# A change to a kernel

A Trainium2 kernel in raw Bass. Each change is traced through the code before it is run; then its result is given, and at the end why.

## The inputs

From the reference program:

~~~python
D_MODEL = 1024
BATCH = 1
SEQ = 256
DEPTH = 2
N_A_LAYERS = DEPTH // 2
N_B_LAYERS = DEPTH - N_A_LAYERS
N_META = 16
EPS = 1e-6
NEG_INF = -1e30
D_FF = 2816
GLA_HEADS = 4
GLA_DK = D_MODEL // 2 // GLA_HEADS
GLA_DV = D_MODEL // GLA_HEADS
GLA_QK = GLA_HEADS * GLA_DK
GLA_V = GLA_HEADS * GLA_DV
GLA_RANK = 16
GLA_TAU = 16.0
GLA_IN = 2 * GLA_QK + 2 * GLA_V + GLA_RANK
CHUNK = 64
N_Q_HEADS = 16
N_KV_HEADS = 4
HEAD_DIM = 64
GROUP = N_Q_HEADS // N_KV_HEADS
WINDOW = 128
ROT_DIM = HEAD_DIM // 4
ROPE_THETA = 500000.0
DEPTH_2 = 1
HG_HEADS = 4
HG_DK = 128
HG_DV = 128
HG_KEY_WIDTH = HG_HEADS * HG_DK
HG_WIDTH = HG_HEADS * HG_DV
HG_CHUNK = 64
MB_HEADS = 8
MB_DH = 64
MB_WIDTH = MB_HEADS * MB_DH
MB_BLOCK = 256
MB_TOPK = 3
MB_QCHUNK = 16
REL_BUCKETS = 32
REL_MAX_DIST = 128
N_GROUPS = 4
EXPERTS_PER_GROUP = 8
N_EXPERTS = N_GROUPS * EXPERTS_PER_GROUP
TOP_K = 2
EXPERT_HIDDEN = 512
MOE_BLOCK = 128
DN_ALPHA = (2.0 * DEPTH_2) ** 0.25
DN_BETA = (8.0 * DEPTH_2) ** -0.25
def setup_inputs(seed=0):
    out = dict(first_inputs(seed))
    for name, value in second_inputs(seed + 1).items():
        if name != "x":
            out[name + "_2"] = value
    return out
def setup_inputs(seed=0):
    import zlib
    import numpy as np
    out = dict(_drawn_inputs(seed))
    spreads = {}
    factors = {'gla_norm': 2.706,
     'kv_norm': 3.182,
     'swa_sinks': 8.0,
     'b_in_2': 8.0,
     'lb_logits_2': 7.995,
     'hg_norm_g_2': 3.565,
     'rel_bias_2': 3.22,
     'b_group_2': 38.335,
     'b_expert_2': 24.197,
     'ln2_b_2': 2.809}
    for name, (base, spread) in spreads.items():
        noise = np.random.default_rng([zlib.crc32(name.encode()), seed]).standard_normal(out[name].shape)
        drawn = base * np.exp(spread * noise) if base else spread * noise
        out[name] = __import__('jax').numpy.asarray(drawn.astype(out[name].dtype))
    for name, factor in factors.items():
        out[name] = (out[name] * factor).astype(out[name].dtype)
    return out
~~~

## The kernel

This version passes the check below. Parts that the changes do not touch are left out, as marked.

~~~python
from contextlib import ExitStack
import numpy as np
import concourse.bass as bass
from concourse import mybir
F32 = mybir.dt.float32
F32R = mybir.dt.float32r
I32 = mybir.dt.int32
U32 = mybir.dt.uint32
ALU = mybir.AluOpType
ACT = mybir.ActivationFunctionType
AX = mybir.AxisListType.X
P = 128
D = 1024
KT = D // P
SEQ = 256
META = 16
TA = SEQ + META
FF = 2816
FT = FF // P
EPS = 1e-6
LN_EPS = 1e-5
GH, GDK, GDV, CH = 4, 128, 256, 64
RANK = 16
NEG = -1e30
ALPHA = float(2.0 ** 0.25)
NE, EH = 32, 512
ARENA = 19008
SLOTS = 64
MAXB = NE + 2 * SEQ // SLOTS
RAW = 2
PARTS = 4
UNIT = 2 * KT * P
OUT_UNIT = FT * P
HALF = OUT_UNIT // 2
EXP_UNITS = 6
C_COLS = {}
# ... lines 37 to 40 left out
NC_COLS = sum(n for _, n in C_COLS.values())
LEVELS = [64, 32, 16, 8, 4, 2, 1, 0]
P_COLS = {}
# ... lines 44 to 47 left out
NP_COLS = sum(n for _, n in P_COLS.values())
# ... lines 49 to 88 left out
    def __init__(self):
        self.n = 0
    def take(self, n):
        first, self.n = self.n, self.n + n
        return first
class Tiles:
    def __init__(self, uses, banks, n):
        self.banks, self.base = banks, {b: uses[b] for b in banks}
        for i in range(n):
            uses[banks[i % len(banks)]] += 1
    def at(self, i, it=0, body=0):
        b = self.banks[i % len(self.banks)]
        return b, self.base[b] + i // len(self.banks) + it * (body // len(self.banks))
def two_blocks(nc, xT, w_units, w_out_units, w_gate_up, w_down, table, levels, params, rows, out):
    ctx = ExitStack()
    with ctx:
        def sb(name, shape, dt=F32):
            return ctx.enter_context(nc.sbuf_tensor(name, shape, dt))
        def sem(name):
            return ctx.enter_context(nc.semaphore(name))
# ... lines 109 to 119 left out
        small = sb("small", [P, 320])
        cst = sb("cst", [P, NC_COLS])
        par = sb("par", [P, NP_COLS])
        halfg = sb("halfg", [P, 96])
# ... lines 124 to 126 left out
        with before_moe as early:
            def eb(name, shape, dt=F32):
                return early.enter_context(nc.sbuf_tensor(name, shape, dt))
# ... lines 130 to 132 left out
            with ExitStack() as ffn_only:
                hid_hi = ffn_only.enter_context(nc.sbuf_tensor("hid_hi", [P, FT * TA], F32R))
                hid_lo = ffn_only.enter_context(nc.sbuf_tensor("hid_lo", [P, FT * TA], F32R))
# ... lines 136 to 139 left out
        ps = [ctx.enter_context(nc.psum_tensor(f"ps{b}", [P, 512], F32)) for b in range(8)]
        ln1_rows = nc.dram_tensor("ln1_rows", [1, 2 * D], F32, kind="Internal").ap()
        bias_rows = nc.dram_tensor("bias_rows", [8, P * 384], F32, kind="Internal").ap()
        def C(name, a=0, b=None, parts=slice(0, P)):
            at, n = C_COLS[name]
            return cst[parts, at + a:at + (n if b is None else b)]
        def W(name, a=0, b=None, parts=slice(0, P)):
            at, n = P_COLS[name]
            return par[parts, at + a:at + (n if b is None else b)]
        def gain(g, m, table=par):
            at = P_COLS["gains"][0] if table is par else 0
            return table[:, at + g * KT + m:at + g * KT + m + 1]
        place = [0]
        def room(n):
            at = place[0]
            place[0] += n
            assert place[0] <= ARENA, place[0]
            return arena[:, at:at + n]
        w_route = hw[:, 0:KT * 36]
        R_SUM, R_BIAS, LN_STATS, LN_MV = slice(110, 146), slice(146, 182), 184, 208
        LN_RS, LN_STD, LN_NEG, LN_SHIFT = slice(212, 214), slice(214, 216), slice(216, 218), slice(218, 220)
        m_lg, m_lb = zg[:, 0:D], zg[:, D:2 * D]
        def tile(buf, m, t, w=TA):
            return buf[:, m * w:m * w + t]
# ... lines 164 to 201 left out
        def moe_room(n):
            at = place[0]
            place[0] += n
            assert place[0] <= moe.shape[1], place[0]
            return moe[:, at:at + n]
# ... lines 207 to 221 left out
        m_t = moe_room(6 * P)
        m_zero = moe_room(P)
        m_xT = moe_room(KT * P)
        m_h = moe_room(256)
# ... lines 226 to 264 left out
        MAIN = [0, 1, 2, 3]
        G_INDEX = {0: 0, 1: 2, 2: 3, 3: 5}
        plan = {}
        def ffn_plan(n):
            plan[f"in{n}"] = (units.take(FT), Tiles(uses, MAIN, 2 * FT))
            plan[f"out{n}"] = (units.take(KT), Tiles(uses, MAIN, KT))
        def tiles(name, banks, n):
            plan[name] = Tiles(uses, banks, n)
# ... lines 273 to 311 left out
        SECTIONS = ["z", "hq", "ga", "gb", "hgate", "mq", "mk", "hi", "mv"]
# ... lines 313 to 329 left out
        N_UNITS = units.n
        tiles("e_gather", [4], 1)
        tiles("e_gather_2", [5], 1)
        E_BASE = {b: uses[b] for b in range(4, 8)}
# ... lines 334 to 336 left out
        for key, val in plan.items():
# ... lines 338 to 349 left out
            else:
                runs.append((0, row, first, n))
                row += n
        is_out = [False] * N_UNITS
        for kind, _, first, n in runs:
            for u in range(first, first + n):
                is_out[u] = bool(kind)
        def half_size(u):
            return HALF if is_out[u] else UNIT // 2
        def raw_slot(u, a, n):
            return raw[:, (u % RAW) * OUT_UNIT + a:(u % RAW) * OUT_UNIT + a + n]
        def part(w, c, a, n):
            return w[:, (c % PARTS) * HALF + a:(c % PARTS) * HALF + a + n]
        @block.sync
        def _(sp):
            sp.dma_start(h[:, :], xT).then_inc(x_in, 16)
            sp.dma_start(par[:, :], params).then_inc(params_in, 16)
            def load(kind, row, u, it=0):
                n = OUT_UNIT if kind else UNIT
                src = (w_out_units if kind else w_units)[bass.ds(row + RAW * it, 1), :, :]
                if not isinstance(it, int) or u >= RAW:
                    sp.wait_ge(lo_made, 2 * (u - RAW) + 2 + 2 * RAW * it)
                sp.dma_start(raw_slot(u, 0, n), src.rearrange("a p n -> (a p) n")).then_inc(landed[u % RAW], 16)
            for kind, row, first, n in runs:
# ... lines 374 to 376 left out
                if head:
                    sp.dma_start(cst[:, :], table).then_inc(consts_in, 16)
                row, first, n = row + head, first + head, n - head
                with sp.Fori(0, n // RAW) as it:
# ... lines 381 to 384 left out
            def load_expert(e, slot, wait=None):
                for i in range(EXP_UNITS):
                    if wait is not None:
                        sp.wait_ge(exp_begun, wait + i)
                    if i < 4:
                        src = w_gate_up[bass.ds(e, 1), 2 * P * i:2 * P * (i + 1), :]
                    else:
                        src = w_down[bass.ds(e, 1), 2 * P * (i - 4):2 * P * (i - 3), :]
                    at = slot * EXP_UNITS + i
                    sp.dma_start(ring[:, at * UNIT:(at + 1) * UNIT],
                                 src.rearrange("a (p k) n -> p (a k n)", k=2)).then_inc(e_landed[at], 16)
# ... lines 396 to 442 left out
        def _(pe):
            def mm(out_ap, lhsT, rhs, start, stop):
                return nc.tensor.matmul(out_ap, lhsT, rhs, start=start, stop=stop, skip_group_check=True)
            def turn(out_ap, in_ap):
                k = in_ap.shape[0]
                return nc.tensor.transpose(out_ap, in_ap, C("ident", 0, k, slice(0, k)))
            def free(t):
                if not isinstance(t[1], int) or t[1] > 0:
                    pe.wait_ge(evac[t[0]], t[1])
                return ps[t[0]]
            def taken(t):
                pe.wait_ge(evac[t[0]], t[1] + 1)
            def arrive(u, j, it=0):
                c = 2 * u + j
                pe.wait_ge(lo_made, c + 1 + 2 * RAW * it)
                return c
            def three(out_ap, hi, lo, moving_hi, moving_lo, start, stop):
                first = mm(out_ap, hi, moving_hi, start, False)
                mm(out_ap, hi, moving_lo, False, False)
                return first, mm(out_ap, lo, moving_hi, False, stop)
            def project_as_made(u, T, i, src, w, x_base):
                ts = [T.at(i), T.at(i + 1)]
# ... lines 465 to 513 left out
            def stat_begin(n, w):
                t = plan[f"stat{n}"].at(0)
                bank = free(t)
                pe.wait_ge(sq_used, 7 * (n // 2 + 1))
                mm(bank[:, 0:w], C("ones"), acc[:, 0:w], True, False)
            def stat_end(n, w):
                t = plan[f"stat{n}"].at(0)
                pe.wait_ge(sq_made, 8 * (n // 2 + 1))
                mm(ps[t[0]][:, 0:w], C("ones"), sq[:, 1, 0:w], False, True).then_inc(full[t[0]], 1)
                for _ in range(6):
                    mm(ps[6][:, 0:w], C("ones"), C("cos", 0, w), True, True)
            def stat(n, w, columns=False):
                t = plan[f"stat{n}"].at(0)
                pe.wait_ge(sums_made, n // 2 + 1)
                bank = free(t)
                for i in range(2):
                    m = mm(bank[:, 0:w], C("ones"), tile(zg, i, w), i == 0, i == 1)
                if columns:
                    for s, (a, size) in enumerate(((0, P), (P, P), (SEQ, META))):
                        for i in range(2):
                            m = mm(bank[0:size, 300 + s:301 + s], zg[:, i * TA + a:i * TA + a + size],
                                   C("ones", 0, 1), i == 0, i == 1)
                m.then_inc(full[t[0]], 1)
            X, HID = (x_hi, x_lo), (hid_hi, hid_lo)
# ... lines 538 to 565 left out
            def first_stat():
                pe.wait_ge(consts_in, 16)
                pe.wait_ge(params_in, 16)
                stat(0, TA)
                for i in range(8):
                    t = plan["bias"].at(i)
                    bank = free(t)
                    mm(bank[:, 0:384], W("rel_bias", i, i + 1, slice(0, 32)).to_broadcast([32, P]),
                       C("onehot", 0, 384, slice(0, 32)), True, True).then_inc(full[t[0]], 1)
# ... lines 575 to 621 left out
            for i in range(GH):
                taken(plan["kwT"].at(i))
                T = plan["kv"]
# ... lines 625 to 633 left out
            for i in range(GH):
                taken(plan["att"].at(i))
                taken(plan["kv"].at(3 * i + 2))
                for half in range(2):
                    t = plan["o"].at(2 * i + half)
                    bank = free(t)
                    c0 = i * GDV + half * P
                    mm(bank[:, 0:P], g_v[:, c0:c0 + P], g_att[:, i * TA:i * TA + P], True, False)
                    mm(bank[:, P:2 * P], g_v[:, D + c0:D + c0 + P], g_att[:, i * TA + P:i * TA + 2 * P], False, False)
                    mm(bank[:, SEQ:TA], g_vm[0:META, c0:c0 + P], g_att[0:META, i * TA + SEQ:(i + 1) * TA], False, False)
                    for c in range(4):
                        st = g_s[:, (i * 4 + c) * GDV + half * P:(i * 4 + c) * GDV + (half + 1) * P]
                        m = mm(bank[:, c * CH:(c + 1) * CH], st, g_q[:, i * TA + c * CH:i * TA + (c + 1) * CH],
                               False, c == 3)
                    m.then_inc(full[t[0]], 1)
            for i in range(GH):
                taken(plan["o"].at(2 * i + 1))
                t = plan["gst"].at(i)
                bank = free(t)
                mm(bank[:, 0:TA], C("ones"), tile(g_sq, 2 * i, TA), True, False)
                mm(bank[:, 0:TA], C("ones"), tile(g_sq, 2 * i + 1, TA), False, True).then_inc(full[t[0]], 1)
            u0, T = plan["gout"]
            for j in range(4):
                project(u0 + j, T, 2 * j, X, TA, x_base=None if j else 16,
                        between=(lambda: stat_begin(3, TA)) if j == 3 else None)
            stat_end(3, TA)
            ffn(1, 24, TA, lambda: stat(4, TA))
            u0, T = plan["ks"]
            project(u0, T, 0, HID, TA, x_base=32)
            u0, T = plan["vs"]
            project_tokens(u0, T, 0, HID, ((0, P), (P, P), (SEQ, META)), lambda: stat(6, TA, True))
            for i in range(2):
                taken(plan["ks"][1].at(i))
                t = plan["krot"].at(i)
                bank = free(t)
                mm(bank[:, 0:TA], C("rot"), tile(s_kraw, i, TA), True, True).then_inc(full[t[0]], 1)
            ffn(2, 40, SEQ)
            u0, T = plan["sq"]
            def rotate(j):
                for i in (2 * j, 2 * j + 1):
                    taken(plan["sq"][1].at(i))
                    t = plan["qrot"].at(i)
                    bank = free(t)
                    mm(bank[:, 0:SEQ], C("rot"), s_q[:, i * SEQ:(i + 1) * SEQ], True, True).then_inc(full[t[0]], 1)
            for j in range(4):
                project(u0 + j, T, 2 * j, X, SEQ, x_base=None if j else 48,
                        between=(lambda: stat(8, SEQ)) if j == 1 else None)
                if j:
                    rotate(j - 1)
            rotate(3)
            def attend(names, groups, first, pb, pitch, pT, q_of, k_of, v_of, segs, done, lag=0):
                S, TT, V = (plan[x] for x in names)
                def scores(g):
                    done(g)
                    for u in range(4):
                        n, b = divmod(u, 2)
                        t = S.at(4 * g + u)
                        bank = free(t)
                        hs = slice(64 * b, 64 * b + 64)
                        for at, size, key in segs(n):
                            m = mm(bank[:, at:at + size], q_of(g, hs, n), k_of(g, hs, key, size), True, True)
                        m.then_inc(full[t[0]], 1)
                def outputs(g):
                    t = V.at(g)
                    bank = free(t)
                    for u in range(4):
                        n, b = divmod(u, 2)
                        taken(TT.at(4 * g + u))
                        ss = segs(n)
                        for s, (at, size, key) in enumerate(ss):
                            a = (g % (1 + lag) * 4 + u) * 384 + s * P
                            m = mm(bank[64 * b:64 * b + 64, n * P:(n + 1) * P], v_of(g, b, key, size),
                                   pT[0:size, a:a + P], s == 0, s == len(ss) - 1)
                    m.then_inc(full[t[0]], 1)
                scores(0)
                for g in range(groups):
                    if g + 1 < groups:
                        scores(g + 1)
                    for u in range(4):
                        n, b = divmod(u, 2)
                        t = TT.at(4 * g + u)
                        bank = free(t)
                        pe.wait_ge(p_ready, first + 4 * g + u + 1)
                        for s, (at, size, key) in enumerate(segs(n)):
                            a = ((g % 2) * 4 + u) * pitch + at
                            p = pb[:, a:a + size]
                            m = turn(bank[0:size, s * P:(s + 1) * P], p)
                        m.then_inc(full[t[0]], 1)
                    if g >= lag:
                        outputs(g - lag)
                if lag:
                    outputs(groups - 1)
            swa_segs = (((0, P, 0), (P, META, SEQ)), ((0, P, 0), (P, P, P), (SEQ, META, SEQ)))
            attend(("ss", "sT", "sv"), 8, 0, a_p, TA, a_pT,
                   lambda g, hs, n: s_q[hs, g * SEQ + n * P:g * SEQ + (n + 1) * P],
                   lambda g, hs, key, size: kT[hs, g // 4, key:key + size],
                   lambda g, b, key, size: vs[0:size, key // P, (2 * (g // 4) + b) * 64:(2 * (g // 4) + b) * 64 + 64],
                   lambda n: swa_segs[n],
                   lambda g: pe.wait_ge(q_roped, g + 1), lag=1)
            u0, T = plan["sout"]
            for j in range(4):
                project(u0 + j, T, 2 * j, X, SEQ, x_base=None if j else 56,
                        between=(lambda: stat_begin(9, SEQ)) if j == 3 else None)
            stat_end(9, SEQ)
            ffn(3, 64, SEQ, lambda: stat(10, SEQ))
            def level(n):
                if n == 0:
                    taken(plan["hq"][1].at(3))
                if LEVELS[n]:
                    pe.wait_ge(lvl_ready, n + 1)
                for p in range(2):
                    t = plan["lvl"].at(2 * n + p)
                    bank = free(t)
                    for i in range(4):
                        a = i * SEQ + p * P
                        left, right = (b_qk, b_qk) if LEVELS[n] else (b_kf, b_q)
                        m = mm(bank[:, i * P:(i + 1) * P], left[:, a:a + P], right[:, a:a + P], True, True)
                    m.then_inc(full[t[0]], 1)
            def section(name, js=None):
                u0, T = plan[name]
                for j in js if js is not None else range(4 if name in ("ga", "gb") else 2):
                    project(u0 + j, T, 2 * j, X, SEQ, x_base=72 if (name, j) == ("z", 0) else None)
            section("z")
            section("hq")
            for j in range(4):
                section("ga", [j])
                if j >= 2:
                    level(j - 2)
            for j in range(4):
                section("gb", [j])
                level(j + 2)
            for j in range(2):
                section("hgate", [j])
                level(j + 6)
            section("mq")
            section("mk")
            pe.wait_ge(lvl_ready, len(LEVELS))
            t = plan["cross"].at(0)
            bank = free(t)
            for i in range(4):
                m = mm(bank[:, i * P:(i + 1) * P], b_qk[:, i * SEQ:i * SEQ + P], b_qk[:, i * SEQ + P:(i + 1) * SEQ], True, True)
            m.then_inc(full[t[0]], 1)
            for name in ("hi", "mv"):
                u0, T = plan[name]
                for j in range(2):
                    project_tokens(u0 + j, T, 2 * j, X, ((0, P), (P, P)))
            taken(plan["cross"].at(0))
            taken(plan["hi"][1].at(3))
            for i in range(4):
                t = plan["ho"].at(i)
                bank = free(t)
                v0, v1 = b_v[:, i * P:(i + 1) * P], b_v[:, 512 + i * P:512 + (i + 1) * P]
                mm(bank[:, 0:P], v0, b_att[:, i * P:(i + 1) * P], True, False)
                mm(bank[:, P:SEQ], v1, b_att[:, 512 + i * P:512 + (i + 1) * P], False, False)
                mm(bank[:, P:SEQ], v0, b_att[:, 1024 + i * P:1024 + (i + 1) * P], False, True).then_inc(full[t[0]], 1)
            for i in range(4):
                taken(plan["ho"].at(i))
                t = plan["hst"].at(i)
                bank = free(t)
                mm(bank[:, 0:SEQ], C("ones"), b_sq[:, i * SEQ:(i + 1) * SEQ], True, True).then_inc(full[t[0]], 1)
            moba_segs = (((0, P, 0),), ((0, P, 0), (P, P, P)))
            def moba_ready(g):
                if g == 0:
                    taken(plan["mk"][1].at(3))
                    taken(plan["mv"][1].at(3))
            attend(("bs", "bT", "bv"), 4, 32, b_p, SEQ, b_pT,
                   lambda g, hs, n: b_mq[hs, g * SEQ + n * P:g * SEQ + (n + 1) * P],
                   lambda g, hs, key, size: b_mk[hs, g * SEQ + key:g * SEQ + key + size],
                   lambda g, b, key, size: b_mv[0:size, key // P * 512 + (2 * g + b) * 64:key // P * 512 + (2 * g + b) * 64 + 64],
                   lambda n: moba_segs[n], moba_ready)
            for name, at in (("pa", 0), ("pb", 4)):
                u0, T = plan[name]
                for j in range(2):
                    project(u0 + j, T, 4 * j, X, SEQ, kt=4, n_tiles=4, at=at, x_base=None if j else 80 + at)
            u0, T = plan["wo"]
            t_route = plan["route"].at(0)
            def tokens(m):
                taken(T.at(m))
                x_tiles = [plan["xtok"].at(2 * p + m // 4) for p in range(2)]
                if m == 0:
                    free(t_route)
                for p in range(2):
                    if m % 4 == 0:
                        free(x_tiles[p])
                    xs = h[:, m * TA + p * P:m * TA + (p + 1) * P]
                    x = turn(ps[x_tiles[p][0]][:, m % 4 * P:(m % 4 + 1) * P], xs)
                    if m % 4 == 3:
                        x.then_inc(full[x_tiles[p][0]], 1)
                for p in range(2):
                    xs = h[:, m * TA + p * P:m * TA + (p + 1) * P]
                    r = mm(ps[t_route[0]][:, p * 64:p * 64 + 36], xs, w_route[:, m * 36:(m + 1) * 36],
                           m == 0 and p == 0, m == KT - 1)
                if m == KT - 1:
                    r.then_inc(full[t_route[0]], 1)
            def tokens_2(j):
                tokens(2 * j)
                tokens(2 * j + 1)
            for j in range(4):
                project(u0 + j, T, 2 * j, X, SEQ, x_base=None if j else 88,
                        between=(lambda: tokens_2(2)) if j == 3 else None)
                if 1 <= j < 3:
                    tokens_2(j - 1)
            tokens_2(3)
            pe.wait_ge(y_ready, 1)
            for i in range(4):
                if i == 3:
                    taken(t_route)
                m = mm(ps[i][:, :], m_zero, cst[:, 0:512], True, False)
            m.then_inc(y_zeroed, 1)
            pe.wait_ge(m_ready, 1)
            t = plan["pos"].at(0)
            bank = free(t)
            M0, M1 = m_r[:, 0:32], m_r[:, 32:64]
            mm(bank[:, 0:32], C("upper"), M0, True, True)
            mm(bank[:, 32:64], C("upper"), M1, True, False)
            mm(bank[:, 32:64], C("ones"), M0, False, True).then_inc(full[t[0]], 1)
            t = plan["cnt"].at(0)
            bank = free(t)
            mm(bank[:, 0:32], C("ones"), M0, True, False)
            mm(bank[:, 0:32], C("ones"), M1, False, True).then_inc(full[t[0]], 1)
            def gather(bank, half):
                for i in range(4):
                    kt = 4 * half + i
                    for p in range(2):
                        m = mm(bank[:, i * P:(i + 1) * P], m_x[:, p * D + kt * P:p * D + (kt + 1) * P],
                               m_P[:, p * P:(p + 1) * P], p == 0, p == 1)
                return m
            def combine():
                for p in range(2):
                    for n in range(2):
                        hs = slice(64 * n, 64 * n + 64)
                        for y in m_y:
                            m = mm(ps[2 * p + n][:, :], m_pT[hs, p * P:(p + 1) * P], y[hs, :], False, False)
                return m
            def expert(pair, s):
                b = 2 * pair + s
                if s == 0:
                    pe.wait_ge(evac[4], E_BASE[4] + b)
                pe.wait_ge(evac[5], E_BASE[5] + b)
                for i in range(4):
                    pe.wait_ge(e_landed[s * EXP_UNITS + i], 8 * (b - s) + 16)
                    for kk in range(2):
                        k = 2 * i + kk
                        for j in range(2):
                            a = (s * EXP_UNITS + i) * UNIT + kk * D
                            wt = ring[:, a:a + D].rearrange("p (g n) -> p g n", g=2)[:, :, 256 * j:256 * j + 256]
                            m = mm(ps[5][64 * j:64 * j + 64, :].rearrange("p (g n) -> p g n", g=2),
                                   m_xT[:, k * P + s * 64:k * P + s * 64 + 64], wt, k == 0, k == KT - 1)
                            if kk == 0 and j == 0:
                                m.then_inc(exp_begun, 1)
                m.then_inc(full[5], 1)
                pe.wait_ge(evac[6], E_BASE[6] + b)
                pe.wait_ge(evac[7], E_BASE[7] + b)
                combine()
                pe.wait_ge(pw_made, b + 1)
                for p in range(2):
                    turn(ps[6][:, 256 + p * P:256 + (p + 1) * P], m_PP[:, (2 * s + p) * P:(2 * s + p + 1) * P])
                for p in range(2):
                    m = mm(ps[7][:, 0:1], m_PW[:, (2 * s + p) * P:(2 * s + p + 1) * P], C("ones", 0, 1), p == 0, p == 1)
                m.then_inc(pw_turned, 1)
                pe.wait_ge(evac[5], E_BASE[5] + b + 1)
                for c in range(2):
                    m = turn(ps[6][:, c * P:(c + 1) * P], m_h[:, c * P:(c + 1) * P])
                m.then_inc(full[6], 1)
                if s == 0:
                    pe.wait_ge(p_made, pair + 2)
                else:
                    pe.wait_ge(evac[4], E_BASE[4] + b)
                gather(ps[4], s).then_inc(full[4], 1)
                pe.wait_ge(ht_made, b + 1)
                pe.wait_ge(w_taken, b + 1)
                for i in range(2):
                    pe.wait_ge(e_landed[s * EXP_UNITS + 4 + i], 8 * (b - s) + 16)
                    for kk in range(2):
                        k = 2 * i + kk
                        for n in range(2):
                            a = (s * EXP_UNITS + 4 + i) * UNIT + kk * D + n * 512
                            m = mm(ps[7][64 * n:64 * n + 64, :], m_hT[:, kk * P + 64 * i:kk * P + 64 * i + 64],
                                   ring[:, a:a + 512], k == 0, k == 3)
                            if kk == 0 and n == 0:
                                m.then_inc(exp_begun, 1)
                m.then_inc(full[7], 1)
            pe.wait_ge(x2_ready, 2)
            pe.wait_ge(p_made, 1)
            for half, name in enumerate(("e_gather", "e_gather_2")):
                t = plan[name].at(0)
                gather(free(t), half).then_inc(full[t[0]], 1)
            pe.wait_ge(table_ready, 1)
            n_pairs = pe.value_load(meta_i[0:1, MAXB:MAXB + 1], min_val=4, max_val=MAXB // 2)
            taken(plan["cnt"].at(0))
            with pe.Fori(0, n_pairs) as pair:
                for s in range(2):
                    expert(pair, s)
            pe.wait_ge(evac[7], E_BASE[7] + 2 * n_pairs)
            pe.wait_ge(evac[6], E_BASE[6] + 2 * n_pairs)
            combine().then_inc(y_done, 1)
        @block.scalar
        def _(act):
            chain, ahead = [0], [0]
            def did(ins):
                ins.then_inc(act_chain, 1)
                chain[0] += 1
            def own():
                act.wait_ge(act_chain, chain[0])
            def filled(t):
                act.wait_ge(full[t[0]], t[1] + 1)
                return ps[t[0]]
            def split_half(u, j, it=0, filled_since=False):
                n = half_size(u)
                c = 2 * u + j
                act.wait_ge(landed[u % RAW], 16 * (u // RAW + 1) + 16 * it)
                if (not isinstance(it, int) or c >= PARTS) and not filled_since:
                    act.wait_ge(half_begun, c - PARTS + 2 + 2 * RAW * it)
                nc.scalar.activation(part(w_hi, c, 0, n), raw_slot(u, j * n, n), ACT.Copy).then_inc(hi_made, 1)
            def split(u, it=0):
                split_half(u, 0, it)
                split_half(u, 1, it)
            def split_to(u, halves=2):
                while ahead[0] < min(2 * u + halves, 2 * N_UNITS):
                    split_half(ahead[0] // 2, ahead[0] % 2)
                    ahead[0] += 1
            def square(q, src, w):
                if q % 8 >= 2:
                    act.wait_ge(sq_used, 7 * (q // 8) + q % 8 - 1)
                nc.scalar.activation(sq[:, q % 2, 0:w], src, ACT.Square).then_inc(sq_made, 1)
            def high(m, src, w, dst=x_hi, **scale):
                nc.scalar.activation(tile(dst, m, w), src, ACT.Copy, **scale).then_inc(xhi_made, 1)
            def operands(n, w, gain_of, also=None):
                for m in range(KT):
                    if n:
                        act.wait_ge(h_ready, 8 * (n // 2 - 1) + m + 1)
                    if also is not None:
                        high(m, tile(h, m, w), w, hid_hi, scale=also(m))
                    else:
                        high(m, tile(h, m, w), w, scale=gain_of(m))
                    nc.scalar.activation(tile(zg, m, w), tile(h, m, w), ACT.Square).then_inc(squared, 1)
                if n:
                    nc.scalar.activation(sq[:, 0, 0:w], var[:, 0:w], ACT.Square,
                                         scale=float((EPS * D / P) ** 0.5)).then_inc(eps_made, 1)
                if also is not None:
                    for m in range(KT):
                        high(m, tile(h, m, w), w, scale=gain_of(m))
            def root(t, src, dst):
                act.wait_ge(evac[t[0]], t[1] + 1)
                nc.scalar.activation(dst, src, ACT.Sqrt).then_inc(std_made, 1)
            def root_stat(n, w, columns=False):
                t = plan[f"stat{n}"].at(0)
                bank = filled(t)
                if n == 0:
                    act.wait_ge(eps_set, 1)
                if columns:
                    nc.scalar.activation(small[:, 252:254], bank[:, 300:302], ACT.Sqrt, scale=1.0 / D)
                    nc.scalar.activation(small[0:META, 254:255], bank[0:META, 302:303], ACT.Sqrt, scale=1.0 / D)
                if n % 2 or n == 0:
                    nc.scalar.activation((var if n else std)[:, 0:w], bank[:, 0:w], ACT.Sqrt, bias=small[:, 264:265],
                                         scale=1.0 / D).then_inc(evac[t[0]], 1)
                else:
                    nc.scalar.activation(std[:, 0:w], bank[:, 0:w], ACT.Sqrt, scale=1.0 / D).then_inc(evac[t[0]], 1)
            def branch_out(name, n, g, table, w, per=2):
                u0, T = plan[name]
                nc.scalar.preload_act_table(ACT.Sqrt)
                for m in range(KT):
                    split_to(u0 + m // per + 1)
                    if m == KT - 1:
                        split_to(u0 + m // per + 2, 1)
                    t = T.at(m)
                    bank = filled(t)
                    square(8 * (n // 2) + m, bank[:, 0:w], w)
                    nc.scalar.activation(tile(zg, m, w), bank[:, 0:w], ACT.Copy,
                                         scale=gain(g, m, table)).then_inc(evac[t[0]], 1)
                root_stat(n, w)
                u = u0 + (KT - 1) // per + 2
                if u < N_UNITS:
                    split_half(u, 1, filled_since=True)
                    ahead[0] += 1
            def ffn(n, g, w):
                u0, T = plan[f"in{n}"]
                def gate(j, it):
                    tg = T.at(2 * j, it, 4)
                    act.wait_ge(evac[tg[0]], tg[1] + 1)
                    nc.scalar.activation(tile(sg, j, w), tile(sg, j, w), ACT.Silu).then_inc(gate_silu, 1)
                with act.Fori(0, FT // 2 - 1) as it:
                    for j in range(2):
                        gate(j, it)
                        split(u0 + j + 2, it)
                ahead[0] = 2 * (u0 + FT)
                for j in range(2):
                    gate(j, FT // 2 - 1)
                    split_to(u0 + FT + j)
                branch_out(f"out{n}", 2 * G_INDEX[n] + 1, g, halfg, w, 1)
            act.wait_ge(params_in, 16)
            act.wait_ge(x_in, 16)
            operands(0, TA, lambda m: gain(0, m))
            split_to(plan["in0"][0] + 1)
            act.wait_ge(lb_in, 2)
            nc.scalar.activation(small[:, 0:8], small[:, 0:8], ACT.Exp).then_inc(lb_exp, 1)
            root_stat(0, TA)
            for i in range(8):
                t = plan["bias"].at(i)
                nc.scalar.activation(b_br[:, i * 384:(i + 1) * 384], filled(t)[:, 0:384], ACT.Copy)\
                    .then_inc(evac[t[0]], 1)
            ffn(0, 1, TA)
            act.wait_ge(bias_out, 8 * 16)
            operands(2, TA, lambda m: gain(2, m))
            split_to(plan["r"][0] + 1)
            root_stat(2, TA, True)
            for i in range(8):
                t = plan["r"][1].at(i)
                split_to(plan["r"][0] + i // 2 + 1)
                act.wait_ge(evac[t[0]], t[1] + 1)
# ... lines 1044 to 1095 left out
            def attend(names, groups, first, pb, pitch, pT, widths, n_full, meta, o, sinks, lag=0):
                S, TT, V = (plan[x] for x in names)
                def outputs(g):
                    t = V.at(g)
                    nc.scalar.activation(o[:, g * SEQ:(g + 1) * SEQ], filled(t)[:, 0:SEQ], ACT.Copy).then_inc(evac[t[0]], 1)
# ... lines 1101 to 1137 left out
            def b_in(i):
                return W("b_in", i, i + 1)
            def sect(name, i, dst, func, col):
                t = plan[name][1].at(i)
                split_to(plan[name][0] + i // 2 + 1)
                nc.scalar.activation(dst, filled(t)[:, 0:SEQ], func, bias=b_in(col)).then_inc(evac[t[0]], 1)
# ... lines 1144 to 1173 left out
            for i in range(4):
                root(plan["hst"].at(i), b_e[:, i * SEQ:(i + 1) * SEQ], b_e[:, i * SEQ:(i + 1) * SEQ])
            attend(("bs", "bT", "bv"), 4, 8, b_p, SEQ, b_pT, (P, SEQ), (1, 2), False, b_bo, False)
            split_to(N_UNITS)
            nc.scalar.preload_act_table(ACT.Sqrt)
# ... lines 1179 to 1199 left out
            with act.Fori(0, n_pairs) as pair:
                for s in range(2):
                    b = 2 * pair + s
                    act.wait_ge(full[5], E_BASE[5] + b + 1)
                    act.wait_ge(evac[5], E_BASE[5] + b)
                    nc.scalar.activation(m_sg.rearrange("p (k f) -> p k f", k=2), ps[5][:, 0:256].rearrange("p (f k) -> p k f", k=2),
                                         ACT.Silu).then_inc(silu_made, 1)
                    if s == 1:
                        act.wait_ge(full[4], E_BASE[4] + b)
                        nc.scalar.activation(m_xT[:, 0:512], ps[4][:, :], ACT.Copy).then_inc(evac[4], 1)
                    act.wait_ge(full[6], E_BASE[6] + b + 1)
                    nc.scalar.activation(m_hT, ps[6][:, 0:256], ACT.Copy).then_inc(ht_made, 1)
                    nc.scalar.activation(m_pT, ps[6][:, 256:512], ACT.Copy).then_inc(evac[6], 1)
                    if s == 1:
                        act.wait_ge(full[4], E_BASE[4] + b + 1)
                        nc.scalar.activation(m_xT[:, 512:1024], ps[4][:, :], ACT.Copy).then_inc(evac[4], 1)
            for p in range(2):
                act.wait_ge(fin_centred, p + 1)
# ... lines 1218 to 1226 left out
        def _(dve):
            chain, ahead, stds, highs, sums, turns = [0], [0], [0], [0], [0], [0]
            v = nc.vector
            def did(ins):
                ins.then_inc(dve_chain, 1)
                chain[0] += 1
                return chain[0]
            def own(c=None):
                dve.wait_ge(dve_chain, chain[0] if c is None else c)
            def then(ins):
                did(ins)
                own()
            def filled(t):
                dve.wait_ge(full[t[0]], t[1] + 1)
                return ps[t[0]]
            def mine(t):
                dve.wait_ge(evac[t[0]], t[1] + 1)
            def split_half(u, j, it=0):
                n = half_size(u)
                c = 2 * u + j
                dve.wait_ge(hi_made, c + 1 + 2 * RAW * it)
                v.tensor_tensor(part(w_lo, c, 0, n), raw_slot(u, j * n, n), part(w_hi, c, 0, n).bitcast(F32),
                                ALU.subtract).then_inc(lo_made, 1)
            def split(u, it=0):
                split_half(u, 0, it)
                split_half(u, 1, it)
            def split_to(u, halves=2):
                while ahead[0] < min(2 * u + halves, 2 * N_UNITS):
                    split_half(ahead[0] // 2, ahead[0] % 2)
                    ahead[0] += 1
            def low_part(dst, src):
                return v.tensor_tensor(dst[1], src, dst[0].bitcast(F32), ALU.subtract)
            def to_x(m, src, w):
                dst = tile(x_hi, m, w), tile(x_lo, m, w)
                then(v.tensor_copy(dst[0], src))
                low_part(dst, src).then_inc(x_ready, 1)
            def add_square(n, m, w):
                q = 8 * (n // 2) + m
                dve.wait_ge(sq_made, q + 1)
                if m == 0:
                    v.tensor_copy(acc[:, 0:w], sq[:, q % 2, 0:w]).then_inc(sq_used, 1)
                else:
                    dve.wait_ge(sq_used, 7 * (n // 2) + m)
                    v.tensor_tensor(acc[:, 0:w], acc[:, 0:w], sq[:, q % 2, 0:w], ALU.add).then_inc(sq_used, 1)
            def inverse_root(t, w, mean_of, eps, mid, root, dst):
                bank = filled(t)
                v.tensor_scalar(mid, bank[:, 0:w], 1.0 / mean_of, eps, ALU.mult, ALU.add).then_inc(evac[t[0]], 1)
                stds[0] += 1
                dve.wait_ge(std_made, stds[0])
                then(v.reciprocal(dst, root))
            def inverse_rms(n, w):
                mine(plan[f"stat{n}"].at(0))
                then(v.reciprocal(rs[:, 0:w], (var if n % 2 else std)[:, 0:w]))
            def turn_back(w):
                own()
                then(v.reciprocal(acc[:, 0:w], var[:, 0:w]))
                h3 = h[:, :].rearrange("p (m t) -> p m t", m=KT)[:, :, 0:w]
                q = acc[:, 0:w].rearrange("p (a t) -> p a t", a=1).to_broadcast([P, KT, w])
                v.tensor_tensor(h3, h3, q, ALU.mult).then_inc(turned_back, 1)
                turns[0] += 1
            def low(m, w, factor=None, dst=(x_hi, x_lo), src=None):
                highs[0] += 1
                dve.wait_ge(xhi_made, highs[0])
                src = tile(h, m, w) if src is None else src
                hi = tile(dst[0], m, w).bitcast(F32)
                if factor is None:
                    e = v.tensor_tensor(tile(dst[1], m, w), src, hi, ALU.subtract)
                else:
                    e = v.scalar_tensor_tensor(tile(dst[1], m, w), src, factor, hi, ALU.mult, ALU.subtract)
                e.then_inc(x_ready, 1)
            def sum_squares(w):
                sums[0] += 1
                dve.wait_ge(squared, 8 * sums[0])
                z4 = zg[:, :].rearrange("p (m t) -> p m t", m=KT)
                then(v.tensor_tensor(z4[:, 0:4, 0:w], z4[:, 0:4, 0:w], z4[:, 4:8, 0:w], ALU.add))
                last = v.tensor_tensor(z4[:, 0:2, 0:w], z4[:, 0:2, 0:w], z4[:, 2:4, 0:w], ALU.add)
                if sums[0] > 1:
                    then(last)
                    dve.wait_ge(eps_made, sums[0] - 1)
                    last = v.tensor_tensor(tile(zg, 0, w), tile(zg, 0, w), sq[:, 0, 0:w], ALU.add)
                last.then_inc(sums_made, 1)
            def inverse_rms_columns(n, w):
                inverse_rms(n, w)
                then(v.reciprocal(small[:, 256:259], small[:, 252:255]))
# ... lines 1311 to 1338 left out
            def ffn_in(n, w):
                u0, T = plan[f"in{n}"]
                def hidden(j, it):
# ... lines 1342 to 1345 left out
                    dve.wait_ge(full[tg[0]], tg[1] + 1)
                    v.tensor_tensor(g, ps[tg[0]][:, 0:w], rs[:, 0:w], ALU.mult).then_inc(evac[tg[0]], 1)
                    dve.wait_ge(full[tu[0]], tu[1] + 1)
                    v.tensor_tensor(x, ps[tu[0]][:, 0:w], rs[:, 0:w], ALU.mult).then_inc(evac[tu[0]], 1)
                    mine(tu)
                    dve.wait_ge(gate_silu, FT * n + 2 * it + j + 1)
# ... lines 1352 to 1468 left out
                def state(c):
                    return g_s[:, (i * 4 + c) * GDV:(i * 4 + c + 1) * GDV]
                def decay(c):
                    return g_dec[:, i * 4 + c:i * 4 + c + 1]
# ... lines 1473 to 1532 left out
            def rotate(i):
                t = plan["qrot"].at(i)
                bank = filled(t)
                mine(plan["sq"][1].at(i))
                q = s_q[:, i * SEQ:(i + 1) * SEQ]
                x = s_t[:, (i % 2) * SEQ:(i % 2 + 1) * SEQ]
                did(v.tensor_tensor(q, q, C("cos", 0, SEQ), ALU.mult))
                v.tensor_tensor(x, bank[:, 0:SEQ], C("sin", 0, SEQ), ALU.mult).then_inc(evac[t[0]], 1)
                own()
                mine(t)
                v.tensor_tensor(q, q, x, ALU.add).then_inc(q_roped, 1)
# ... lines 1544 to 1556 left out
            def attend(names, groups, first, pb, pitch, widths, mask_of, sinks, between=None):
                S = plan[names[0]]
# ... lines 1559 to 1627 left out
            def merge(n):
                for p in range(2):
                    t = plan["lvl"].at(2 * n + p)
                    bank = filled(t)
                    mask = b_lv[:, n * P:(n + 1) * P].bitcast(U32).rearrange("p (a s) -> p a s", a=1).to_broadcast([P, 4, P])
                    v.copy_predicated(b_att[:, p * 512:(p + 1) * 512].rearrange("p (a s) -> p a s", a=4), mask,
                                      bank[:, :].rearrange("p (a s) -> p a s", a=4)).then_inc(evac[t[0]], 1)
            for n in range(8):
# ... lines 1636 to 1638 left out
                G = 4 * SEQ // (2 * half)
# ... lines 1640 to 1677 left out
            def finish_head(i):
                r = b_e[:, i * SEQ:(i + 1) * SEQ]
                stds[0] += 1
                dve.wait_ge(std_made, stds[0])
                then(v.reciprocal(r, r))
                mine(plan["hgate"][1].at(i))
                o = b_a[:, i * SEQ:(i + 1) * SEQ]
                then(v.scalar_tensor_tensor(o, o, W("hg_norm", i, i + 1), r, ALU.mult, ALU.mult))
                then(v.tensor_tensor(o, o, b_sg[:, i * SEQ:(i + 1) * SEQ], ALU.mult))
                to_x(i, o, SEQ)
            def moba_bias(g, u):
                head = 2 * g + u % 2
                return b_bias[:, head * SEQ + P:(head + 1) * SEQ] if u < 2 else b_bias[:, head * SEQ:(head + 1) * SEQ]
            attend(("bs",), 4, 8, b_p, SEQ, (P, SEQ), moba_bias, False, finish_head)
            for m in range(4):
                mine(plan["bv"].at(m))
# ... lines 1694 to 1709 left out
            for i in range(KT):
# ... lines 1711 to 1715 left out
                v.scalar_tensor_tensor(tile(h, i, SEQ), tile(h, i, SEQ), ALPHA, filled(t)[:, 0:SEQ], ALU.mult, ALU.add)\
                    .then_inc(evac[t[0]], 1)
            did(v.memset(m_zero, 0.0))
            did(v.tensor_scalar(m_pT, cst[:, 0:2 * P], 0.0, None, ALU.mult))
            did(v.tensor_scalar(m_y[0], cst[:, 0:512], 0.0, None, ALU.mult))
            v.tensor_scalar(m_y[1], cst[:, 0:512], 0.0, None, ALU.mult).then_inc(y_ready, 1)
            for p in range(2):
                last = v.bn_stats(small[:, LN_STATS + 12 * p + 6:LN_STATS + 12 * p + 12],
# ... lines 1724 to 1745 left out
            def two(x):
                return x.rearrange("p (a n) -> p a n", a=2)
            def spread(col, n):
                return col.rearrange("p (a n) -> p a n", n=1).to_broadcast([P, 2, n])
            def first_max(x, n, top, tmp, one):
                then(v.tensor_reduce(top, two(x), AX, ALU.max))
                then(v.tensor_tensor(two(tmp), two(x), spread(top, n), ALU.is_equal))
                places = C("iota", 0, n).rearrange("p (a n) -> p a n", a=1).to_broadcast([P, 2, n])
                then(v.scalar_tensor_tensor(two(tmp), two(tmp), -64.0, places, ALU.mult, ALU.add))
                then(v.tensor_reduce(r_["place"], two(tmp), AX, ALU.min))
                then(v.tensor_tensor(two(one), two(tmp), spread(r_["place"], n), ALU.is_equal))
# ... lines 1757 to 1791 left out
            def col(x, i):
                return r_[x][:, i:i + 1]
            def choose():
                for p in range(2):
                    e = v.tensor_scalar(m_t[:, p * P:(p + 1) * P], C("iota"), col("dest", p), None, ALU.is_equal)
                return e
            def choose_2():
                for p in range(2):
                    e = v.scalar_tensor_tensor(m_P[:, p * P:(p + 1) * P], C("iota"), col("dest", 2 + p),
                                               m_t[:, p * P:(p + 1) * P], ALU.is_equal, ALU.add)
                return e
            def weigh():
                for p in range(2):
                    v.tensor_scalar(m_t[:, (2 + p) * P:(3 + p) * P], C("iota"), col("dest", p), col("w1", p),
                                    ALU.is_equal, ALU.mult)
                    e = v.tensor_scalar(m_t[:, (4 + p) * P:(5 + p) * P], C("iota"), col("dest", 2 + p), col("w2", p),
                                        ALU.is_equal, ALU.mult)
                return e
            def weigh_2(s):
                for p in range(2):
                    a, b, chosen = (x[:, at * P + s * 64:at * P + s * 64 + 64].rearrange("p (a s) -> p a s", a=1)
                                    .to_broadcast([P, 2, 64]) for x, at in ((m_t, 2 + p), (m_t, 4 + p), (m_P, p)))
                    at = slice((2 * s + p) * P, (2 * s + p + 1) * P)
                    v.tensor_tensor(m_PW[:, at].rearrange("p (a s) -> p a s", a=2), a, b, ALU.add)
                    e = v.tensor_copy(m_PP[:, at].rearrange("p (a s) -> p a s", a=2), chosen)
                return e
            def move_on():
                return v.tensor_scalar(r_["dest"], r_["dest"], -2.0 * SLOTS, None, ALU.add)
# ... lines 1820 to 1849 left out
            with dve.Fori(0, n_pairs) as pair:
                for s in range(2):
# ... lines 1852 to 1861 left out
                    dve.wait_ge(silu_made, b + 1)
                    v.tensor_tensor(m_h.rearrange("p (k f) -> p k f", k=2), ps[5][:, 256:512].rearrange("p (f k) -> p k f", k=2),
                                    m_sg.rearrange("p (k f) -> p k f", k=2), ALU.mult).then_inc(evac[5], 1)
                    dve.wait_ge(pw_turned, b + 1)
                    v.tensor_copy(m_w[:, 0:1], ps[7][:, 0:1]).then_inc(w_taken, 1)
                    if s == 0:
                        dve.wait_ge(parts_made, b + 4)
# ... lines 1869 to 1872 left out
                    dve.wait_ge(full[7], E_BASE[7] + b + 1)
                    v.tensor_scalar(m_y[0], ps[7][:, :], m_w[:, 0:1], None, ALU.mult).then_inc(yhi_made, 1)
                    dve.wait_ge(yhi_made, b + 1)
                    v.scalar_tensor_tensor(m_y[1], ps[7][:, :], m_w[:, 0:1], m_y[0].bitcast(F32), ALU.mult, ALU.subtract)\
                        .then_inc(evac[7], 1)
            dve.wait_ge(y_done, 1)
            for p in range(2):
                for n in range(4):
                    o = m_o[:, p * D + n * 256:p * D + (n + 1) * 256]
                    x = m_x[:, p * D + n * 256:p * D + (n + 1) * 256].rearrange("p (k f) -> p f k", k=2)
                    y = ps[2 * p + n // 2][:, n % 2 * 256:(n % 2 + 1) * 256]
                    did(v.scalar_tensor_tensor(o.rearrange("p (f k) -> p f k", k=2), x, ALPHA,
                                               y.rearrange("p (f k) -> p f k", k=2), ALU.mult, ALU.add))
# ... lines 1886 to 1901 left out
def kernel(x, meta_tokens, norm_gains, w_ffn_in, w_ffn_out, gla_w_in, gla_w_gate, gla_b_gate, gla_norm, gla_w_out,
# ... lines 1903 to 1909 left out
    def by_feature(w):
        n = w.shape[1] // 256
        return w.reshape(KT, P, n, 2, P).transpose(2, 1, 3, 0, 4).reshape(n, P, UNIT)
    def by_token(w):
        n = w.shape[1] // 256
        return w.reshape(KT, P, n, 256).transpose(2, 1, 0, 3).reshape(n, P, UNIT)
    def short(w):
        return w.reshape(4, P, 2, 4, P).transpose(2, 1, 3, 0, 4).reshape(2, P, UNIT)
    def ffn_in(w):
        return by_feature(np.stack([w[:, :FF].reshape(D, FT, P), w[:, FF:].reshape(D, FT, P)], axis=2).reshape(D, 2 * FF))
# ... lines 1920 to 1939 left out
    def cols(vec):
        return vec.reshape(-1, P).T
# ... lines 1942 to 1962 left out
    rows = np.ascontiguousarray(np.broadcast_to(
        np.concatenate([b2[1024:1536], b2[3072:3584], a["ln2_g_2"][0], a["ln2_b_2"][0]]), (P, 3072)))
    nc = bacc.Bacc("TRN2", target_bir_lowering=False, num_devices=1)
    arrays = {"xT": xT, "w_units": w_units, "w_out_units": w_out_units, "w_gate_up": a["w_gate_up_2"][0],
              "w_down": a["w_down_2"][0], "table": table, "levels": levels, "params": params, "rows": rows}
    arrays = {k: np.ascontiguousarray(v) for k, v in arrays.items()}
    aps = [nc.dram_tensor(k, v.shape, mybir.dt.from_np(v.dtype), kind="ExternalInput").ap() for k, v in arrays.items()]
    out = nc.dram_tensor("out", (1, SEQ, D), F32, kind="ExternalOutput").ap()
# ... lines 1971 to 1974 left out
~~~

## The check

Each version is built for the chip and then run in the instruction-level simulator with its race detector on. The run must end, and the outputs must be finite and agree with the reference within bounds. A version can fail by a data race, a semaphore race, a deadlock, NaN or inf, wrong values, a read of memory that it has not written, or a refusal by the build. The simulator fills memory that was never written with NaN and refuses most reads of bytes that still belong to an earlier tile.

## Change 1, to the kernel above

~~~diff
--- before.py
+++ after.py
@@ -840,6 +840,8 @@
                     taken(t_route)
                 m = mm(ps[i][:, :], m_zero, cst[:, 0:512], True, False)
             m.then_inc(y_zeroed, 1)
+            for _ in range(10):
+                mm(ps[0][:, :], m_zero, cst[:, 0:512], False, False)
             pe.wait_ge(m_ready, 1)
             t = plan["pos"].at(0)
             bank = free(t)
~~~

### Trace

1. The diff has one hunk, in the tensor-engine program, after `m.then_inc(y_zeroed, 1)` and before `pe.wait_ge(m_ready, 1)`. It adds ten matmuls `mm(ps[0][:, :], m_zero, cst[:, 0:512], False, False)`. They read `m_zero` (128 columns) and `cst` columns 0 to 511, and write the whole of bank 0. No semaphore, shape, tag or allocation changes.

2. Is the operand form legal? The existing loop issues `m = mm(ps[i][:, :], m_zero, cst[:, 0:512], True, False)` for i = 0..3. The added instruction differs only in the start flag. The output is 512 fp32 columns, 2048 bytes, exactly one 2 KiB bank. The stationary operand is 128 columns and the moving operand 512. `skip_group_check=True` is passed by `mm`, so a continuing group with no stop is not checked here. Legal.

3. What values arrive? Trip i = 0 starts bank 0, so every column is overwritten with 0 times `cst`. The Trainium skill's PSUM page says a starting matmul overwrites and sets the written bits, and a later one without that flag adds where the bit is set. Added trips 1, 5 and 10 each add `m_zero`ᵀ·`cst`. `did(v.memset(m_zero, 0.0))` makes every product 0 while `cst` is finite. The existing four matmuls already feed the same `cst` columns into all four sums, so a NaN there would already be in the output. Bank 0 stays 0 after trip 10.

4. Are the bits of bank 0 needed in a particular state later? The next writer of this bank in the printed code is `combine()`, with p = 0, n = 0, as `mm(ps[2 * p + n][:, :], ..., False, False)`. It wants set bits and a sum of 0. Both hold, because none of the ten clears anything.

5. Are `m_zero` and `cst` written before the read? `pe.wait_ge(y_ready, 1)` stands before the loop. The DVE issues the memset, then three zeroing instructions, the last carrying `y_ready`. The added reads follow that same wait on the same queue. `cst` was waited for through `consts_in` in `first_stat`. Closed for the first write.

6. Could another engine touch bank 0 while the ten run? The `wo` tiles were evacuated: `tokens(m)` does `taken(T.at(m))` for m = 0..7, and `tokens_2(3)` ends with m = 7 before the loop. The route tile is awaited only at i = 3 by `taken(t_route)`, before the last zeroing matmul and so before all ten. Any outstanding reader of bank 0 would already face the i = 0 matmul. The later readers of `ps[2 * p + n // 2]` on the DVE follow `dve.wait_ge(y_done, 1)`, raised by the final `combine()`. The skill's PSUM page states that matmuls complete in program order, so the ten are finished by then.

7. Do "pos" or "cnt" land on bank 0? Their plan lines are left out. A starting matmul there would clear the running sums' bits, and the expert loop uses 4 to 7 for its own work. In any case they follow the ten on the same engine, and their readers wait on `full`.

8. Does anything released by `y_zeroed` overwrite `m_zero` or `cst`? The increment stays on the i = 3 matmul, so the ten are not covered by it. No waiter is printed. `m_zero = moe_room(P)` has its own 128 columns between `m_t` and `m_xT`; `moe_room` only advances `place[0]`. No printed line writes `m_zero` again. `cst` is still needed afterwards through `C("ident")`, `C("ones")`, `C("iota")` and `C("upper")`; no printed line rewrites its first 512 columns. Whether a left-out line waits for `y_zeroed` remains open, with no printed fault.

9. Can the added work stall or upset counts? The ten wait on nothing and increment nothing, so `evac`, `full` and `E_BASE` are unchanged. `pe.wait_ge(m_ready, 1)` is merely reached later. No cycle arises.

10. Weighing: the additions are zero-valued accumulations into an already started bank, which fits keeping the array busy during routing. The riskiest access is the late read of `m_zero` past `y_zeroed`; its private room from `m_zero = moe_room(P)` closes it as far as the printed lines go. The forecast is a pass, with a data race on `m_zero` or `cst` as the remaining possibility.

Verdict before the run: it passes the check (chance of passing: 84 in 100).

### Result

The version passed the check. It also gave the right result on a Trainium2 chip.

## Why change 1 passed

A near version failed with a data race:

~~~text
PsumBankConflict: PSUM bank conflict (core 0): Activation READ(ps7) and the earlier PE WRITE(ps7) both use PSUM bank 7, partitions 0-31, and nothing orders them: the earlier instruction is PE instruction #9806 and engine Activation is only synchronized with PE instructions through #9794.
Prior Instruction I-7872 :  PE Matmult out=[dt.float32@ps7_set:[[512, 128], [1, 512]]] in=[dt.float32@cst_set:[[2896, 128], [1, 512]], dt.float32@moe_set+8348:[[11328, 128], [1, 128]]] start_tensor_calc=True stop_tensor_calc=True tile_size=(128, 128) tile_position=(0, 0) 
[cut]
~~~

From that version to this one:

~~~diff
--- before.py
+++ after.py
@@ -842,5 +842,5 @@
             m.then_inc(y_zeroed, 1)
             for _ in range(10):
-                mm(ps[7][:, :], m_zero, cst[:, 0:512], True, True)
+                mm(ps[0][:, :], m_zero, cst[:, 0:512], False, False)
             pe.wait_ge(m_ready, 1)
             t = plan["pos"].at(0)
~~~

The easiest place to break was the bank the ten added matmuls write, because they carry no wait and no increment. Bank 0 is safe: the existing loop has already zeroed it, and the added matmuls run on the same engine behind `taken(t_route)` and the four starting matmuls. With `False, False` they add `m_zero` times `cst`, which is zero, and clear no written bits. The next printed user is `combine()`, also a tensor-engine matmul without the start flag. Once the ten are issued, the printed DVE lines read the bank only after `dve.wait_ge(y_done, 1)`, which the last `combine()` raises.

The near version ran the same ten on `ps[7]` with `True, True`. Its message names an Activation READ of ps7 and PE instruction #9806, while Activation was synchronized with PE only through #9794. Those ten neither wait for a reader of bank 7 nor raise a semaphore themselves, and by the message nothing else orders the Activation read against them. Which line issues that read is left out. The rule, two engines on one bank and quadrant unordered, comes from the message and the PSUM page of the Trainium skill. Moving to `ps[0]` removes that pair: no printed Activation line reads `ps[0]` between the ten and the final `combine()`.

The trace in hindsight. Steps 4 and 6 decided it: set bits and a zero sum for `combine()`, and ordering of earlier and later users of bank 0. Step 8 says `m_zero` lies "between `m_t` and `m_xT`", which the three `moe_room` lines confirm. Step 7 rested on left-out plan lines for "pos" and "cnt", and step 8 left open whether anything released by `y_zeroed` overwrites `m_zero` or `cst`; the pass settles both for the simulator's run, and the separate chip result was right. The trace did not compare bank 0 with the other banks, where the near version's conflict lay.

To carry over. When matmuls without an increment are added as filler, check which other engines may still read the chosen PSUM bank or use it next, and whether a wait or a later increment orders them; also check that the start flag leaves any running sum's written bits intact.
